# A change to a kernel

A Trainium2 kernel in raw Bass. Each change is traced through the code before it is run; then its result is given, and at the end why.

## The inputs

From the reference program:

~~~python
D_MODEL = 1024
BATCH = 1
SEQ = 512
DEPTH = 2
GRID_W = 64
CTX_LEN = 256
N_EVEN = (DEPTH + 1) // 2
N_ODD = DEPTH // 2
FOURIER_GROUPS = 4
FOURIER_DIM = 128
FOURIER_WIDTH = FOURIER_GROUPS * FOURIER_DIM
NA_HEADS = 8
NA_HEAD_DIM = 64
NA_WIDTH = NA_HEADS * NA_HEAD_DIM
NA_KH_MAX = 8
NA_KW = 16
AB_IN = FOURIER_WIDTH + 3 * NA_WIDTH
AB_OUT = FOURIER_WIDTH + NA_WIDTH
DIFF_HEADS = 8
DIFF_HEAD_DIM = 64
DIFF_V_DIM = 2 * DIFF_HEAD_DIM
DIFF_QK_WIDTH = DIFF_HEADS * 2 * DIFF_HEAD_DIM
DIFF_V_WIDTH = DIFF_HEADS * DIFF_V_DIM
ROPE_THETA = 10000.0
Q_BLOCK = 128
MLP_HIDDEN = 4 * D_MODEL
NORM_EPS = 1e-6
SUBLN_EPS = 1e-5
NEG_INF = -1e30
kernel_name = 'hybrid_fourier_natten_diffattn_dit'
_drawn_inputs = setup_inputs
def setup_inputs(seed: int = 0) -> dict:
    key = jax.random.key(seed)
    ks = jax.random.split(key, 22)
    D = D_MODEL
    def nrm(k, shape, scale):
        return jax.random.normal(k, shape, jnp.float32) * scale
    return {
        'x': nrm(ks[0], (BATCH, SEQ, D), 1.0),
        'c': nrm(ks[1], (BATCH, D), 1.0),
        'ctx': nrm(ks[2], (BATCH, CTX_LEN, D), 1.0),
        'c_ctx': nrm(ks[3], (D,), 1.0),
        'w_mod': nrm(ks[4], (DEPTH, D, 6 * D), 0.5 * D ** -0.5),
        'b_mod': nrm(ks[5], (DEPTH, 6 * D), 0.02),
        'norm_mix_g': 1.0 + nrm(ks[6], (DEPTH, D), 0.02),
        'norm_mlp_g': 1.0 + nrm(ks[7], (DEPTH, D), 0.02),
        'w_mlp_in': nrm(ks[8], (DEPTH, D, MLP_HIDDEN), D ** -0.5),
        'w_mlp_out': nrm(ks[9], (DEPTH, MLP_HIDDEN, D), MLP_HIDDEN ** -0.5),
        'w_in_ab': nrm(ks[10], (N_EVEN, D, AB_IN), D ** -0.5),
        'w_out_ab': nrm(ks[11], (N_EVEN, AB_OUT, D), AB_OUT ** -0.5),
        'na_rpb': nrm(ks[12], (N_EVEN, NA_HEADS, 2 * NA_KH_MAX - 1, 2 * NA_KW - 1), 0.1),
        'w_qkv_diff': nrm(ks[13], (N_ODD, D, 2 * DIFF_QK_WIDTH + DIFF_V_WIDTH), D ** -0.5),
        'w_out_diff': nrm(ks[14], (N_ODD, DIFF_V_WIDTH, D), DIFF_V_WIDTH ** -0.5),
        'diff_lq1': nrm(ks[15], (N_ODD, DIFF_HEAD_DIM), 0.1),
        'diff_lk1': nrm(ks[16], (N_ODD, DIFF_HEAD_DIM), 0.1),
        'diff_lq2': nrm(ks[17], (N_ODD, DIFF_HEAD_DIM), 0.1),
        'diff_lk2': nrm(ks[18], (N_ODD, DIFF_HEAD_DIM), 0.1),
        'diff_subln_g': 1.0 + nrm(ks[19], (N_ODD, DIFF_V_DIM), 0.02),
        'final_norm_g': 1.0 + nrm(ks[20], (D,), 0.02),
    }
def setup_inputs(seed=0):
    import zlib
    import numpy as np
    out = dict(_drawn_inputs(seed))
    spreads = {}
    factors = {'norm_mix_g': 8.0,
     'norm_mlp_g': 4.524,
     'na_rpb': 8.0,
     'diff_lq1': 6.785,
     'diff_lk1': 8.0,
     'diff_lq2': 7.208,
     'diff_lk2': 200.0,
     'diff_subln_g': 200.0,
     'final_norm_g': 25.963}
    for name, (base, spread) in spreads.items():
        noise = np.random.default_rng([zlib.crc32(name.encode()), seed]).standard_normal(out[name].shape)
        drawn = base * np.exp(spread * noise) if base else spread * noise
        out[name] = jnp.asarray(drawn.astype(out[name].dtype))
    for name, factor in factors.items():
        out[name] = (out[name] * factor).astype(out[name].dtype)
    return out
~~~

## The kernel

This version passes the check below. Parts that the changes do not touch are left out, as marked.

~~~python
from contextlib import ExitStack, contextmanager
import numpy as np
import concourse.bass as bass
from concourse import mybir
F32 = mybir.dt.float32
F32R = mybir.dt.float32r
ALU = mybir.AluOpType
ACT = mybir.ActivationFunctionType
AX = mybir.AxisListType
P = 128
D = 1024
KT = D // P
LAT, CTX = 512, 256
TOK = LAT + CTX
NT = TOK // P
ROWS, COLS = 8, 64
HEADS, HD = 8, 64
HID_BLOCKS = 4
# ... lines 19 to 25 stand in the diff
    FIRST[_name] = UNITS
    UNITS += _n
SLOTS = 4
AHEAD = 3
WINDOW = [0, 64, 192, 256]
VARIANT = [0, 1, 1, 2]
# ... lines 32 to 40 left out
NTILES = HPAIRS * NT
class Steps:
    def __init__(self, eng, sem):
        self.eng, self.sem, self.n = eng, sem, 0
# ... lines 45 to 49 left out
    def loop(self, count, per):
        base = self.n
        with self.eng.Fori(0, count) as i:
            self.n = base + i * per
            yield i
        self.n = base + count * per
def build(nc, t):
    ctx = ExitStack()
    with ctx:
        base = 16512
        def at(name, shape, dt, offset):
            return nc.alloc_sbuf_tensor_at(name, shape, dt, offset=offset)
        size = lambda *shape: int(np.prod(shape)) * 4
# ... lines 63 to 76 left out
        w_hi = at("w_hi", [P, SLOTS, 1024], F32R, whi_at)
        w_lo = at("w_lo", [P, SLOTS, 1024], F32R, wlo_at)
# ... lines 79 to 120 left out
        diag = at("diag", [P, NT, P], F32, scr + size(5, TOK))
        assert scr + size(6, TOK) <= mod_at
        q0 = at("q0", [P, 4, TOK], F32, x_at)
        k0 = at("k0", [P, 4, TOK], F32, x_at + size(4, TOK))
        f_hi = at("f_hi", [P, 4, TOK], F32R, rest)
        f_lo = at("f_lo", [P, 4, TOK], F32R, rest + size(4, TOK))
        y_hi, y_lo = f_hi, f_lo
# ... lines 128 to 133 stand in the diff
        v0s = at("v0s", [P, 3, 512], F32, u_at + size(NT, 512))
        pr_at = u_at + size(NT + 3, 512)
        prob0 = at("prob0", [P, 4, 512], F32, pr_at)
        pt0 = at("pt0", [P, 4, 512], F32, pr_at + size(4, 512))
        bias_at = pr_at + size(8, 512) + size(256)
        bias = at("bias", [P, 2, 2, 3, 256], F32, bias_at)
# ... lines 140 to 163 left out
        v1 = at("v1", [P, NT, D], F32, rest + size(HEADS, LAT + TOK))
# ... lines 165 to 194 left out
        ps = ctx.enter_context(nc.psum_tensor("ps", [P, 8, 512], F32))
        ones = ones_r[:].bitcast(F32)
        def sem(name):
            return ctx.enter_context(nc.semaphore(name))
# ... lines 199 to 205 left out
        lo_made = sem("lo_made")
        unit_done = sem("unit_done")
# ... lines 208 to 242 left out
        dsteps = sem("dsteps")
        f_hi_s = sem("f_hi_s")
        f_out = sem("f_out")
        qk_out = sem("qk_out")
        dft_hi_s = sem("dft_hi_s")
# ... lines 248 to 253 stand in the diff
        v0_out = sem("v0_out")
        bias_ok = sem("bias_ok")
        qh_made = sem("qh_made")
        kh_made = sem("kh_made")
        ql_made = sem("ql_made")
        kl_made = sem("kl_made")
# ... lines 260 to 306 left out
        raw_in = [sem(f"raw_in{i}") for i in range(SLOTS)]
# ... lines 308 to 327 left out
        def keys(t_):
            return [slice(LAT, TOK)] if t_ >= 4 else [slice(WINDOW[t_], WINDOW[t_] + 256), slice(LAT, TOK)]
        def span(g):
            return 512 if g % NT < 4 else 256
# ... lines 332 to 339 left out
        def xa(layer, b, i):
            return 40 * layer + 8 + 8 * b + i
        def ha(layer, b, i):
            return 32 * layer + 8 * b + i
        both = ((0, 0, LAT), (1, LAT, CTX))
# ... lines 345 to 350 stand in the diff
        PAIRS = LAT // 256
        def parts(n):
            return [(xl, 0, slice(0, LAT))] + ([(xc, 1, slice(LAT, TOK))] if n == TOK else [])
        ADDED = {1: 0, 2: 32, 3: 40, 4: 72}
        SPLIT = [6, 4, 4, 4, 4]
        WHOLE = [sum(SPLIT[:i]) for i in range(5)]
        HALF = [sum(KT - s for s in SPLIT[:i]) for i in range(5)]
        def part(i, j):
            if i < 3:
                return (xl, 0, slice(0, LAT), slice(0, LAT)) if j == 0 else (xc, 1, slice(0, CTX), slice(LAT, TOK))
            half = slice(256 * j, 256 * j + 256)
            return xl, 0, half, half
# ... lines 363 to 366 left out
        def f_pair(i):
            return 3 if i == 3 else pair_of(FIRST["f"] + i, i, True)
        block = ctx.enter_context(nc.Block())
        @block.sync
        def _(sp):
            def load_half_mod(m):
                i = mod_slot(m)[0]
                for j in range(2):
                    sl = slice(4 * j, 4 * j + 4)
                    sp.dma_start(mod_w[i][:, sl], t["w_mod"][chunk_of(m)][:, sl]).then_inc(big_in[i][j], 16)
# ... lines 377 to 382 left out
            def load_unit(u, s, first=False):
                if not first:
                    sp.wait_ge(lo_made, u - (SLOTS - 1))
                src = t["units"][bass.ds(u, 1)].rearrange("o p n -> p (o n)")
                sp.dma_start(raw[:, s], src).then_inc(raw_in[s], 16)
            def load_mod(b, j, k):
                sp.wait_ge(mod_used, 24 * b + 8 * j + k + 1)
                src = t["w_mod"][bass.ds(mod_chunk(b, j), 1), :, k, :].rearrange("o p n -> p (o n)")
                sp.dma_start(mod_ring[:, k % RING], src).then_inc(mod_in[k % RING], 16)
# ... lines 392 to 407 left out
            def load_early(m, j):
                sp.wait_ge(early_used, 2 * (m - 5) + j + 1)
                sl = slice(4 * j, 4 * j + 4)
                sp.dma_start(mod_w[2][:, sl], t["w_mod"][m][:, sl]).then_inc(big_in[2][j], 16)
            for u in range(FIRST["out0"]):
                load_unit(u + SLOTS, u % SLOTS)
                if u == FIRST["v0"]:
                    sp.wait_ge(unit_done, FIRST["v0"])
# ... lines 416 to 424 left out
            for j in range(3):
                sp.wait_ge(v0_out, j + 2)
                sp.dma_start(v0s[0:64, j], v0[64:128, j]).then_inc(shift_in[j], 16)
                sp.dma_start(v0s[64:128, j], v0[0:64, j + 1]).then_inc(shift_in[j], 16)
# ... lines 429 to 453 left out
            sp.dma_start(cosb[:], t["cos"]).then_inc(table_in, 16)
            sp.dma_start(sinb[:], t["sin"]).then_inc(table_in, 16)
# ... lines 456 to 477 left out
        def _(pool):
            def low(u, s, pieces=1):
                pool.wait_ge(hi_made, u + 1)
                for p in range(pieces):
                    sl = slice(p * (1024 // pieces), (p + 1) * (1024 // pieces))
                    ins = nc.gpsimd.tensor_tensor(w_lo[:, s, sl], raw[:, s, sl], w_hi[:, s, sl].bitcast(F32),
                                                  op=ALU.subtract)
                ins.then_inc(lo_made, 1)
# ... lines 486 to 488 left out
            def norm(i, nxt):
                if i:
                    low(nxt + AHEAD, (nxt + AHEAD) % SLOTS, 4)
                tok = part(i, 1)[3]
                for k in range(KT):
# ... lines 494 to 498 left out
                    nc.gpsimd.tensor_tensor(h_lo[:, k, tok], tmp_b[:, k % 2, tok], h_hi[:, k, tok].bitcast(F32),
                                            op=ALU.subtract).then_inc(h_made, 1)
# ... lines 501 to 533 left out
            def out_low(j):
                hp, sl = j // 3, slice(256 * (j % 3), 256 * (j % 3) + 256)
# ... lines 536 to 585 left out
            def out_square(m):
                pool.wait_ge(o1, m + 1)
                sl = slice(256 * (m % 2), 256 * (m % 2) + 256)
# ... lines 589 to 617 left out
        def _(act):
            def high(u, s, n):
                act.wait_ge(raw_in[s], n)
                if not isinstance(u, int) or u >= SLOTS:
                    act.wait_ge(unit_done, u - (SLOTS - 1))
                nc.scalar.activation(w_hi[:, s], raw[:, s], ACT.Copy).then_inc(hi_made, 1)
            def high_u(u):
                high(u, u % SLOTS, 16 * (u // SLOTS + 1))
# ... lines 626 to 637 left out
            def squares_part(i, m, j):
                x, _, cols, tok = part(i, j)
# ... lines 640 to 647 left out
                nc.scalar.activation(tmp_b[:, m % 2, tok], x[:, m, cols], ACT.Square).then_inc(sqp_made[j], 1)
            def norm_root(i, j):
                c = slice(part(i, j)[3].start // P, part(i, j)[3].stop // P)
                act.wait_ge(norm_sum, 2 * i + j + 1)
                nc.scalar.activation(stat[:, 40 + c.start:40 + c.stop], ps[:, 6 + j, 0:width(c)],
                                     ACT.Sqrt, bias=eps_c[:, 0:1], scale=1.0 / D).then_inc(norm_sqrt, 1)
            def h_high(i, j, k):
                _, v, _, tok = part(i, j)
                shift = gate(i // 2, 3 * (i % 2), v, k)
                act.wait_ge(t_made, step(i, j, k) + 1)
                if i == 1 and j == 0 and k == 4:
                    act.wait_ge(unit_done, FIRST["mlp0"])
# ... lines 660 to 663 left out
                nc.scalar.activation(h_hi[:, k, tok], tmp_a[:, k % 2, tok], ACT.Identity, bias=shift).then_inc(hh_made, 1)
# ... lines 665 to 687 left out
            def last_tail():
# ... lines 689 to 698 left out
                nc.scalar.activation(rows_last[:], ps[:, 7, 0:256], ACT.Copy).then_inc(rows_copied, 1)
            def mlp(layer):
                u0 = FIRST[f"mlp{layer}"]
                def blk(b, first, last):
                    for i in range(12 if last else 16):
# ... lines 704 to 706 left out
                        if i < 8:
                            act.wait_ge(unit_done, u + 16 * b + 1)
# ... lines 709 to 730 left out
            def half_rows(m):
                bank = mod_banks(m)[0]
# ... lines 733 to 735 left out
                nc.scalar.activation(mod_acc[:, m % 2], ps[:, bank], ACT.Copy).then_inc(half_out, 1)
# ... lines 737 to 749 left out
            high_u(0)
            half_rows(1)
            high_u(1)
            high_u(2)
# ... lines 754 to 761 left out
            high_u(3)
            for j in range(2):
                for k in range(4, KT):
                    h_high(0, j, k)
            for i in range(4):
                u = FIRST["f"] + i
# ... lines 768 to 775 stand in the diff
            act.wait_ge(table_in, 16)
            nc.scalar.activation(dft_hi[:], dft_raw[:], ACT.Copy).then_inc(dft_hi_s, 1)
            for name, dst, scale in (("q0", q0, -1.0 / 8), ("k0", k0, 1.0)):
                for i in range(4):
                    u = FIRST[name] + i
                    high_u(u + AHEAD)
                    act.wait_ge(unit_done, u + 1)
                    for bank, c0, n in even:
                        ins = nc.scalar.activation(dst[:, i, c0:c0 + n], ps[:, 2 * (u % 2) + bank, 0:n],
                                                   ACT.Copy, scale=scale)
                    ins.then_inc(qk_out, 1)
                    if u in (5, 7, 9):
# ... lines 788 to 806 stand in the diff
                if hp == 1:
                    act.wait_ge(unit_done, FIRST["out0"])
                nc.scalar.activation(q_hi[hp][:], q0[:, hp], ACT.Copy).then_inc(qh_made, 1)
            def keys_high(hp):
                nc.scalar.activation(k_hi[hp][:], k0[:, hp], ACT.Copy).then_inc(kh_made, 1)
            def bias_high(hp, v):
# ... lines 813 to 815 left out
                for i in range(2):
                    nc.scalar.activation(bias_hi[i][v][:], bias[:, hp % 2, i, v], ACT.Copy).then_inc(bh_made, 1)
# ... lines 818 to 824 left out
            def spread_rows(j):
# ... lines 826 to 828 left out
                nc.scalar.activation(o0_raw[j % 2][:], ps[:, 6 + j % 2, 256:512], ACT.Copy).then_inc(rows_out, 1)
            def out_high(j):
                act.wait_ge(od_made, j + 1)
                nc.scalar.activation(o0_hi[:, j // 3, 256 * (j % 3):256 * (j % 3) + 256], o0_raw[j % 2][:],
                                     ACT.Copy).then_inc(oh_made, 1)
            act.wait_ge(mod_done, PE_MODS)
            nc.scalar.activation(ident_r[:], ident[:], ACT.Copy).then_inc(ident_ok, 1)
# ... lines 836 to 842 left out
            act.wait_ge(unit_done, FIRST["out0"])
            for n in range(NT):
                nc.scalar.activation(v0[:, n], ps[:, V0_BANK[n]], ACT.Copy).then_inc(v0_out, 1)
# ... lines 846 to 871 left out
            for i in range(16):
# ... lines 873 to 875 left out
                if i < 8:
                    act.wait_ge(unit_done, u + 1)
                    nc.scalar.activation(k1[:, i, LAT:TOK], ps[:, 2 * (i % 3) + 1, 0:CTX], ACT.Copy).then_inc(kc_out, 1)
            def keys_high1(h):
                nc.scalar.activation(akh[h % 2][:], k1[:, h], ACT.Copy).then_inc(kh1, 1)
            for j in range(2):
                for i in range(4 - j):
                    high_u(FIRST["v1"] + 4 * j + i + AHEAD)
                if j == 0:
                    act.wait_ge(rope_done, 1)
                    act.wait_ge(unit_done, FIRST["v1"] + 4)
                    for n in range(NT):
                        nc.scalar.activation(v1[:, n, 0:512], ps[:, V1_BANK[0][n]], ACT.Copy).then_inc(v1_out, 1)
            nc.scalar.activation(stat[:, 62:63], eps_c[:, 0:1], ACT.Exp)
            act.wait_ge(unit_done, FIRST["v1"] + 6)
# ... lines 891 to 893 left out
            for n in range(0, NT, 2):
                act.wait_ge(v1_full, n + 1)
                nc.scalar.activation(v1[:, n, 512:D], ps[:, V1_BANK[1][n]], ACT.Copy).then_inc(v1_out, 1)
            def turned1(n, j):
# ... lines 898 to 901 left out
                nc.scalar.activation(aturn[m % 2][:, 3 * j:3 * j + 3, P * (n % 2):P * (n % 2) + P],
                                     turn_ps.rearrange("p (c q) -> p c q", c=3), ACT.Copy).then_inc(th1, 1)
            def out_copy(m):
                act.wait_ge(pv1, m + 1)
                nc.scalar.activation(o_raw[:, m // 2, 256 * (m % 2):256 * (m % 2) + 256], out_ps,
                                     ACT.Copy).then_inc(o1, 1)
# ... lines 908 to 919 left out
            def head_high(h):
                act.wait_ge(sub_t, h + 1)
                nc.scalar.activation(o1_hi[:, h], sub_x[:, h % 2], ACT.Copy, scale=subg[:, 1:2]).then_inc(sub_hi, 1)
# ... lines 923 to 955 left out
        def _(dve):
            st = Steps(dve, dsteps)
            V = nc.vector
            tt = V.tensor_tensor
# ... lines 960 to 995 left out
            def extract(b, j, vs, m=None):
                if m is None:
                    bank, buf = 4, mod_acc
                    dve.wait_ge(mod_rows, 4 + 3 * b + j + 1)
                    m = mod_chunk(b, j)
                else:
                    bank, buf = 6, early_acc[m % 2]
# ... lines 1003 to 1031 left out
            def sum_part(i, m, j):
                tok = part(i, j)[3]
# ... lines 1034 to 1038 left out
            def norm_root(i, j):
                c0, c1 = part(i, j)[3].start // P, part(i, j)[3].stop // P
# ... lines 1041 to 1045 left out
            def add_part(i, m, j):
                x, v, cols, _ = part(i, j)
# ... lines 1048 to 1057 left out
            def t_part(i, j, k):
                x, v, cols, tok = part(i, j)
# ... lines 1060 to 1065 left out
            def h_low(i, k):
                _, v, _, tok = part(i, 0)
# ... lines 1068 to 1124 left out
            def result(j, k):
                cols = part(4, j)[2]
                V.scalar_tensor_tensor(out=out_t[:, k, cols], in0=xl[:, k, cols], scalar=gains[:, 4, k:k + 1],
                                       in1=ps[:, 6 + j, 0:width(cols)], op0=ALU.mult, op1=ALU.mult).then_inc(out_made, 1)
            def last_tail():
                tail(4)
                sum_part(4, 5, 1)
                dve.wait_ge(lo_made, UNITS)
# ... lines 1133 to 1145 left out
            def add_x(layer, units, par, i, m, count):
                dve.wait_ge(unit_done, units)
# ... lines 1148 to 1157 left out
            def hidden(layer, b, i):
# ... lines 1159 to 1167 left out
                tt(hid_lo[:, i, 0:n], tmp_b[:, i % 2, 0:n], hid_hi[:, i, 0:n].bitcast(F32),
                   op=ALU.subtract).then_inc(hid_made, 1)
# ... lines 1170 to 1203 left out
            st.wait(V.tensor_scalar(ctmp[:], ctmp[:], 1.0, None, ALU.add))
            st.wait(V.reciprocal(ctmp[:], ctmp[:]))
            st.wait(tt(cact[:], cond[:], ctmp[:], op=ALU.mult))
            V.tensor_copy(cact_wide[:, :, 0:2], cact[:]).then_inc(cact_ok, 1)
            def half_add(m):
                dve.wait_ge(half_turned, half_index(m) + 1)
                c = chunk_of(m)
                tt(mods[:, c], ps[:, mod_banks(m)[1], 0:8].rearrange("p (c v) -> p v c", v=2),
                   b_mod[:, c].unsqueeze(1).broadcast_to([P, 2, 4]), op=ALU.add).then_inc(mod_done, 1)
            dve.wait_ge(x_in, 32)
            tt(ssum[:, 0:LAT], xl[:, 0], xl[:, 0], op=ALU.mult).then_inc(sq_made, 1)
            tt(ssum[:, LAT:TOK], xc[:, 0], xc[:, 0], op=ALU.mult).then_inc(sq_summed, 1)
# ... lines 1216 to 1219 left out
            tt(lam_t[0:HD, 0:2], lam[:, :, 0], lam[:, :, 1], op=ALU.mult).then_inc(lam_ok, 1)
            V.tensor_reduce(group_sum[:], ident[:].rearrange("p (g v) -> p v g", g=4)[:, 0:2], AX.X, ALU.add).then_inc(group_ok, 1)
# ... lines 1222 to 1229 left out
            st.wait(V.scalar_tensor_tensor(out=lam_t[:, 4:5], in0=lam_t[:, 3:4], scalar=LAM_INIT,
                                           in1=lam_t[:, 2:3], op0=ALU.subtract, op1=ALU.subtract))
# ... lines 1232 to 1234 left out
            scales(0, (0,))
            first_norm(0)
            half_add(2)
            half_add(3)
            scales(0, (1,))
            first_norm(1)
# ... lines 1241 to 1249 stand in the diff
                f_low(i)
            early_steps(4, range(4, KT))
            f_low(3)
            early_split(4)
            early_steps(5, range(2))
            dve.wait_ge(dft_hi_s, 1)
            tt(dft_lo[:], dft_raw[:], dft_hi[:].bitcast(F32), op=ALU.subtract).then_inc(dft_lo_s, 1)
            dve.wait_ge(dft_lo_s, 1)
            early_steps(5, (2, 3))
            for m in (5, 6, 7):
                half_add(m + 3)
                extract(0, 0, 2, m - 1)
                early_steps(m, range(4, KT))
                early_split(m)
                if m < 7:
# ... lines 1265 to 1284 stand in the diff
                V.tensor_reduce(stat[:, c:c + 1], ps[:, c, 0:span(g)], AX.X, ALU.min).then_inc(m_made, 1)
            def inverse(g):
                dve.wait_ge(e_made, 2 * g + 2)
                if g >= 4:
                    dve.wait_ge(pv_made, g - 3)
# ... lines 1290 to 1296 left out
            def out_scaled(j):
                dve.wait_ge(rows_out, j + 1)
                tt(o0_raw[j % 2][:], ps[:, 6 + j % 2, 0:256], o0_raw[j % 2][:], op=ALU.mult).then_inc(od_made, 1)
# ... lines 1300 to 1310 left out
            for i in range(4):
                u = FIRST["out0"] + i
# ... lines 1313 to 1323 left out
            for i in range(16):
                u = FIRST["k1"] + i
                src = ps[:, 2 * (i % 3), 0:LAT]
                dst = k1[:, i, 0:LAT] if i < 8 else q1[:, i - 8]
                f = 1.0 if i < 8 else -1.0 / 8
                dve.wait_ge(unit_done, u + 1)
                st.wait(V.stream_shuffle(rt[:, 0], src, swap))
# ... lines 1331 to 1334 left out
                st.wait(tt(dst, rt[:, 1], rt[:, 2], op=ALU.add))
            dve.sem_inc(rope_done, 1)
            for n in range(1, NT, 2):
                if n < NT - 1:
                    dve.wait_ge(v1_full, n + 1)
                else:
                    dve.wait_ge(unit_done, FIRST["out1"])
                V.tensor_copy(v1[:, n, 512:D], ps[:, V1_BANK[1][n]]).then_inc(v1_dve, 1)
# ... lines 1343 to 1353 left out
            def combine(n):
                d = 29 + 2 * (n % 3)
                V.scalar_tensor_tensor(out=aprob[:, n % 3, 0], in0=aprob[:, n % 3, 1], scalar=stat[:, d:d + 1],
                                       in1=aprob[:, n % 3, 0], op0=ALU.mult, op1=ALU.add).then_inc(a1, 1)
# ... lines 1358 to 1375 left out
            def head_scales(g):
# ... lines 1377 to 1379 left out
                tt(sub_rl[:, g], sub_r[:, 1, g], sub_rh[:, g].bitcast(F32), op=ALU.subtract).then_inc(sub_rec, 1)
            head_scales(0)
            for h in range(HEADS + 1):
                if h == 5:
                    head_scales(1)
                if h < HEADS:
# ... lines 1386 to 1388 left out
                    tt(sub_x[:, h % 2], o_raw[:, h], ps[:, 4 + h % 2], op=ALU.mult).then_inc(sub_t, 1)
                if h >= 1:
                    dve.wait_ge(sub_hi, h)
                    V.scalar_tensor_tensor(out=o1_lo[:, h - 1], in0=sub_x[:, (h - 1) % 2], scalar=subg[:, 1:2],
                                           in1=o1_hi[:, h - 1].bitcast(F32), op0=ALU.mult,
                                           op1=ALU.subtract).then_inc(sub_lo, 1)
# ... lines 1395 to 1404 left out
        def _(pe):
            mm = nc.tensor.matmul
            def three(out, a, b, start, stop, last=None):
                mm(out, a[0], b[1], start=start, stop=False)
                mm(out, a[1], b[0], start=False, stop=False)
                return mm(out, a[0], b[0], start=False, stop=stop)
            def unit(u, s, par, hi, lo, chunks, k_wait=None):
                pe.wait_ge(lo_made, u + 1)
# ... lines 1413 to 1419 left out
                ins.then_inc(unit_done, 1)
            def unit_pair(u, s, par, hi, lo, chunks, second_free, k_wait):
                order = [(0, 0), (0, 1), (1, 0), (1, 1)] + [(j, k) for k in range(2, 6) for j in range(2)]
                for j, k in order + [(0, 6), (0, 7), (1, 6), (1, 7)]:
                    if k == 0:
                        if j:
                            second_free()
                        pe.wait_ge(lo_made, u + j + 1)
# ... lines 1428 to 1444 left out
            def norm_sums(i, j):
                tok = part(i, j)[3]
# ... lines 1447 to 1451 left out
            def norm_spread(i, j):
                tok = part(i, j)[3]
# ... lines 1454 to 1456 left out
            def tail(i, u, hi, lo, after_first=None):
                def half(m, j):
                    s, tok = (u + m) % SLOTS, part(i, j)[3]
# ... lines 1460 to 1483 left out
            def first_three(i, u, pairs):
                order = [(0, 0), (0, 1), (1, 0), (1, 1), (0, 2), (1, 2), (0, 3), (1, 3)]
# ... lines 1486 to 1488 left out
                for p in range(2):
                    tok = part(i, p)[3]
                    bank, col = (p, 0) if i < 3 else (0, tok.start)
# ... lines 1492 to 1509 left out
            def head_three(p, steps):
                tok = part(0, p)[3]
                for j, k in steps:
                    u = FIRST["f"] + j
                    if p == 0 and k == 0:
                        pe.wait_ge(lo_made, u + 1)
# ... lines 1516 to 1519 left out
                    if p and k == KT - 1:
                        ins.then_inc(unit_done, 1)
            def values(u, j, start, stop, banks_free=None, order=range(NT), banks=V_BANK, full=None):
                s = u % SLOTS
                pe.wait_ge(lo_made, u + 1)
                for n in order:
                    if banks_free:
                        banks_free(n)
                    for kk in range(2):
                        k = 2 * j + kk
                        ins = three(ps[:, banks[n]], (h_hi[:, k, P * n:P * n + P], h_lo[:, k, P * n:P * n + P]),
                                    (w_hi[:, s, 512 * kk:512 * kk + 512], w_lo[:, s, 512 * kk:512 * kk + 512]),
                                    start and kk == 0, stop and kk == 1)
                    if full and n < NT - 1:
                        ins.then_inc(full, 1)
                ins.then_inc(unit_done, 1)
# ... lines 1536 to 1642 left out
            for i in range(12):
# ... lines 1644 to 1646 left out
                elif i >= 6:
                    pe.wait_ge(qk_out, i - 5)
                if i < 3:
                    continue
                unit(u, u % SLOTS, f_pair(i) if i == 3 else u % 2, *h_t, even)
                if i == 4:
                    half_turn(8)
                elif i in (6, 8, 10):
# ... lines 1655 to 1657 left out
                if i in (5, 6, 8, 10):
                    early_mm(2 + i // 2)
                if i == 3:
                    pe.wait_ge(f_out, 3)
                    half_mm(8)
                elif i in (5, 7, 9):
# ... lines 1664 to 1712 stand in the diff
                    pe.wait_ge(ql_made, hp + 1)
                    pe.wait_ge(kl_made, hp + 1)
                if g >= 2:
                    pe.wait_ge(e_made, 2 * (g - 2) + 2)
                elif g == 1:
                    pe.wait_ge(v0_out, 4)
                tok = slice(P * t_, P * t_ + P)
# ... lines 1720 to 1726 left out
                for j, ks in enumerate(keys(t_)):
                    for n, (a, b) in enumerate(((q_lo, k_hi), (q_hi, k_lo), (q_hi, k_hi))):
                        for i in range(2):
                            ins = mm(ps[:, 2 * (g % 2) + i, 256 * j:256 * j + 256], a[hp][64 * i:64 * i + 64, tok],
# ... lines 1731 to 1743 left out
            def weigh(g):
# ... lines 1745 to 1747 left out
                if g == 0:
                    pe.wait_ge(v0_out, NT)
# ... lines 1750 to 1756 left out
                lat = {0: (v0[:, 0], v0[:, 1]), 1: (v0s[:, 0], v0s[:, 1]), 2: (v0s[:, 1], v0s[:, 2]),
                       3: (v0[:, 2], v0[:, 3])}
                vs = (lat[t_] if t_ < 4 else ()) + (v0[:, 4], v0[:, 5])
                c0 = P * (g % 2)
# ... lines 1761 to 1810 left out
            def scores1(n):
# ... lines 1812 to 1817 left out
                elif n == 0:
                    pe.wait_ge(v1_out, NT + 1)
                else:
                    pe.wait_ge(v1_out, NT + 2)
                    pe.wait_ge(v1_dve, 2)
                tok = slice(P * (n % 4), P * (n % 4) + P)
# ... lines 1824 to 1842 left out
            def turn1(n, j):
# ... lines 1844 to 1847 left out
                else:
                    pe.wait_ge(v1_out, NT + 3)
# ... lines 1850 to 1922 left out
            unit_pair(u, u % SLOTS, u % 2, *o_t, both[:1], lambda: None, head_wait)
            for i in range(2, 4):
                u = FIRST["out1"] + i
                pe.wait_ge(x_added, 40 + i - 1)
                unit(u, u % SLOTS, u % 2, *o_t, both[:1])
# ... lines 1928 to 1930 left out
def _order():
    t = np.arange(LAT)
    return (t % ROWS) * COLS + t // ROWS
def _stationary(w):
    n = w.shape[1] // P
    return w.reshape(KT, P, n, P).transpose(2, 1, 0, 3).reshape(n, P, D)
def _moving(w):
    n = w.shape[1] // 512
    return w.reshape(4, 2, P, n, 512).transpose(3, 0, 2, 1, 4).reshape(4 * n, P, D)
def _mlp(w_in, w_out):
    u = []
    for b in range(HID_BLOCKS):
        u += [_stationary(w_in[:, D * b:D * b + D]), _stationary(w_out[D * b:D * b + D])]
    return u
def _dft(n, order, scale):
    a = 2 * np.pi * (np.outer(order, order) % n) / n
# ... lines 1947 to 1955 stand in the diff
    freq = np.float32(10000.0) ** (-np.arange(nf, dtype=np.float32) / np.float32(nf))
    ang = np.zeros((P, LAT), np.float32)
    sign = np.zeros((P, 1), np.float32)
    for p in range(P):
        pos = order // COLS if p % 64 < 32 else order % COLS
        ang[p] = pos.astype(np.float32) * freq[p % nf]
        sign[p] = -1.0 if p % 32 < nf else 1.0
    cos = np.cos(ang.astype(np.float64)).astype(np.float32)
    sin = (np.sin(ang.astype(np.float64)) * sign).astype(np.float32)
    mask = np.zeros((P, 3, 32), np.float32)
    for v, qt in ((0, 0), (1, 1), (2, 3)):
        col = 16 * qt + np.arange(P) // ROWS
        start = np.clip(col - 8, 0, COLS - 16)
        key = WINDOW[qt] // ROWS + np.arange(32)
        ok = (key[None] >= start[:, None]) & (key[None] < start[:, None] + 16)
        mask[:, v] = np.where(ok, 0.0, -NEG)
    oneh = np.zeros((P, HEADS - 1, 32), np.float32)
# ... lines 1973 to 1975 left out
    return units, dict(dft128=dft128, cos=cos, sin=sin, mask=mask, ident=np.eye(P, dtype=np.float32),
                       oneh=oneh)
def _bias(rpb):
    q = np.arange(P)
    k = np.arange(256)
    out = []
    for v, qt in ((0, 0), (1, 1), (2, 3)):
        qc, qr = 16 * qt + q // ROWS, q % ROWS
        kc, kr = WINDOW[qt] // ROWS + k // ROWS, k % ROWS
        dr = kr[None] - qr[:, None] + 7
        dc = np.clip(kc[None] - qc[:, None], -15, 15) + 15
        out.append(rpb[:, dr, dc])
    return np.stack(out, axis=2)
# ... lines 1989 to 1991 left out
def _layout(i):
    order = _order()
    tables, d = _tables()
    w_ab, w_qkv = i["w_in_ab"][0], i["w_qkv_diff"][0]
    units = ([_stationary(w_ab[:, :1536])] + [tables] + [_moving(w_ab[:, 1536:])] + [_stationary(i["w_out_ab"][0])]
# ... lines 1997 to 2025 left out
~~~

## The check

Each version is built for the chip and then run in the instruction-level simulator with its race detector on. The run must end, and the outputs must be finite and agree with the reference within bounds. A version can fail by a data race, a semaphore race, a deadlock, NaN or inf, wrong values, a read of memory that it has not written, or a refusal by the build. The simulator fills memory that was never written with NaN and refuses most reads of bytes that still belong to an earlier tile.

## Change 1, to the kernel above

~~~diff
--- before.py
+++ after.py
@@ -19,7 +19,7 @@
 EPS, SUB_EPS = 1e-6, 1e-5
 LAM_INIT = 0.8 - 0.6 * float(np.exp(-0.3))
 NEG = -1e30
-STAGES = [("f", 4), ("q0", 4), ("k0", 4), ("dft", 5), ("v0", 4), ("out0", 8), ("mlp0", 64),
+STAGES = [("f", 4), ("q0", 4), ("k0", 4), ("dft", 3), ("v0", 4), ("out0", 8), ("mlp0", 64),
           ("k1", 8), ("q1", 8), ("v1", 8), ("out1", 8), ("mlp1", 64)]
 FIRST, UNITS = {}, 0
 for _name, _n in STAGES:
@@ -128,6 +128,7 @@
         u_at = rest + 2 * size(4, TOK)
         u_hi = at("u_hi", [P, NT, 4, 256], F32R, u_at)
         u_lo = at("u_lo", [P, NT, 4, 256], F32R, u_at + size(NT, 4, 256))
+        u_sum = at("u_sum", [P, NT, 4, 256], F32, u_at + size(NT, 4, 256))
         dft_raw = at("dft_raw", [P, 256], F32, mod_at)
         assert u_at + 2 * size(NT, 4, 256) <= mod_at + size(RING, 512)
         v0 = at("v0", [P, NT, 512], F32, u_at)
@@ -248,6 +249,8 @@
         dft_lo_s = sem("dft_lo_s")
         u_mm = sem("u_mm")
         u_hi_s = sem("u_hi_s")
+        u_copy_s = sem("u_copy_s")
+        u_sum_s = sem("u_sum_s")
         u_lo_s = sem("u_lo_s")
         y_hi_s = sem("y_hi_s")
         y_lo_s = sem("y_lo_s")
@@ -345,6 +348,25 @@
         EVEN = TOK // 2
         even = ((0, 0, EVEN), (1, EVEN, EVEN))
         V_BANK = [0, 1, 2, 3, 6, 7]
+        def fold(p):
+            return p // 2, p % 2
+        def f_parts(i):
+            for bank, c0, n in both if i < 3 else even:
+                lat = max(0, min(LAT, c0 + n) - c0)
+                if lat:
+                    yield bank, 0, lat, (lambda buf, c0=c0, n=lat: buf[:, i, 0:LAT].rearrange(
+                        "p (s q r) -> p q s r", s=2, r=4)[:, c0 // ROWS:(c0 + n) // ROWS])
+                if lat < n:
+                    yield bank, lat, n - lat, lambda buf, c0=c0 + lat, n=n - lat: buf[:, i, c0:c0 + n]
+        def f_ps(i, bank, c0, n):
+            src = ps[:, 2 * f_pair(i) + bank, c0:c0 + n]
+            return src.rearrange("p (q s r) -> p q s r", s=2, r=4) if bank == 0 or c0 == 0 and i == 3 else src
+        def u_pair(buf, n, g):
+            return buf[:, n, 2 * g:2 * g + 2].rearrange("p g c -> p (g c)")
+        def y_half(buf, g, e):
+            return buf[:, g, 0:LAT].rearrange("p (c two r) -> p c two r", two=2, r=ROWS)[:, :, e]
+        def y_ps(g, e):
+            return ps[:, 2 * e + g // 2, 256 * (g % 2):256 * (g % 2) + 256].rearrange("p (c r) -> p c r", r=ROWS)
         V0_BANK = [4, 5, 2, 3, 6, 7]
         V1_BANK = [V_BANK, [2, 3, 4, 5, 6, 7]]
         NORM_TOK = [TOK, TOK, TOK, LAT, LAT]
@@ -768,8 +790,8 @@
                 if i:
                     high_u(u + AHEAD)
                 act.wait_ge(unit_done, u + 1)
-                for bank, c0, n in both if i < 3 else even:
-                    ins = nc.scalar.activation(f_hi[:, i, c0:c0 + n], ps[:, 2 * f_pair(i) + bank, 0:n], ACT.Copy)
+                for bank, c0, n, cols in f_parts(i):
+                    ins = nc.scalar.activation(cols(f_hi), f_ps(i, bank, c0, n), ACT.Copy)
                 ins.then_inc(f_hi_s, 1)
                 if i == 3:
                     half_rows(8)
@@ -788,19 +810,31 @@
                         half_rows((u + 13) // 2)
             act.wait_ge(dft_lo_s, 1)
             act.wait_ge(mod_done, PE_MODS)
-            for n in range(2 * NT):
-                act.wait_ge(u_mm, n + 1)
-                nc.scalar.activation(u_hi[:, n // 2, 2 * (n % 2):2 * (n % 2) + 2].rearrange("p g c -> p (g c)"),
-                                     ps[:, V_BANK[n % 6]], ACT.Copy).then_inc(u_hi_s, 1)
-            for i in range(5):
-                high_u(FIRST["dft"] + i + AHEAD)
-            for g in range(4):
-                act.wait_ge(unit_done, FIRST["dft"] + 4)
-                nc.scalar.activation(y_hi[:, g, 0:LAT], ps[:, g], ACT.Copy).then_inc(y_hi_s, 1)
+            for m in range(4):
+                act.wait_ge(u_mm, m + 1)
+                nc.scalar.activation(u_pair(u_hi, 4 + m // 2, m % 2), ps[:, V_BANK[m]], ACT.Copy).then_inc(u_hi_s, 1)
+            for p in range(5):
+                if p < 4:
+                    g, half = fold(p)
+                    act.wait_ge(u_mm, 5 + 2 * p)
+                    nc.scalar.activation(u_pair(u_sum, 2 * half + 1, g), ps[:, V_BANK[(4 + 2 * p) % 6]],
+                                         ACT.Copy).then_inc(u_copy_s, 1)
+                if p:
+                    g, half = fold(p - 1)
+                    for e in range(2):
+                        act.wait_ge(u_sum_s, 2 * p - 1 + e)
+                        nc.scalar.activation(u_pair(u_hi, 2 * half + e, g), u_pair(u_sum, 2 * half + e, g),
+                                             ACT.Copy).then_inc(u_hi_s, 1)
+            high_u(FIRST["dft"] + AHEAD)
             for g in range(2):
-                act.wait_ge(unit_done, FIRST["dft"] + 5)
+                act.wait_ge(unit_done, FIRST["dft"] + 1)
                 nc.scalar.activation(y_hi[:, 2 * g:2 * g + 2, LAT:TOK],
-                                     ps[:, 6 + g].rearrange("p (g c) -> p g c", g=2), ACT.Copy).then_inc(y_hi_s, 1)
+                                     ps[:, 4 + g].rearrange("p (g c) -> p g c", g=2), ACT.Copy).then_inc(y_hi_s, 1)
+            for e in range(2):
+                high_u(FIRST["dft"] + 1 + e + AHEAD)
+                for g in range(4):
+                    act.wait_ge(unit_done, FIRST["dft"] + 2 + e)
+                    nc.scalar.activation(y_half(y_hi, g, e), y_ps(g, e), ACT.Copy).then_inc(y_hi_s, 1)
             for i in range(2):
                 high_u(FIRST["v0"] + i + AHEAD)
             def queries_high(hp):
@@ -1241,9 +1275,8 @@
             def f_low(i):
                 u = FIRST["f"] + i
                 dve.wait_ge(f_hi_s, i + 1)
-                for bank, c0, n in both if i < 3 else even:
-                    ins = tt(f_lo[:, i, c0:c0 + n], ps[:, 2 * f_pair(i) + bank, 0:n],
-                             f_hi[:, i, c0:c0 + n].bitcast(F32), op=ALU.subtract)
+                for bank, c0, n, cols in f_parts(i):
+                    ins = tt(cols(f_lo), f_ps(i, bank, c0, n), cols(f_hi).bitcast(F32), op=ALU.subtract)
                 ins.then_inc(f_out, 1)
             early_steps(4, range(4))
             for i in range(3):
@@ -1265,20 +1298,35 @@
                     early_steps(m + 1, range(4))
             half_add(11)
             extract(0, 0, 2, 7)
-            for n in range(2 * NT):
-                sl = slice(2 * (n % 2), 2 * (n % 2) + 2)
-                dve.wait_ge(u_hi_s, n + 1)
-                tt(u_lo[:, n // 2, sl].rearrange("p g c -> p (g c)"), ps[:, V_BANK[n % 6]],
-                   u_hi[:, n // 2, sl].rearrange("p g c -> p (g c)").bitcast(F32), op=ALU.subtract).then_inc(u_lo_s, 1)
+            for m in range(4):
+                dve.wait_ge(u_hi_s, m + 1)
+                tt(u_pair(u_lo, 4 + m // 2, m % 2), ps[:, V_BANK[m]], u_pair(u_hi, 4 + m // 2, m % 2).bitcast(F32),
+                   op=ALU.subtract).then_inc(u_lo_s, 1)
+            for p in range(5):
+                if p < 4:
+                    g, half = fold(p)
+                    dve.wait_ge(u_copy_s, p + 1)
+                    dve.wait_ge(u_mm, 6 + 2 * p)
+                    for e in range(2):
+                        tt(u_pair(u_sum, 2 * half + e, g), u_pair(u_sum, 2 * half + 1, g), ps[:, V_BANK[(5 + 2 * p) % 6]],
+                           op=ALU.subtract if e else ALU.add).then_inc(u_sum_s, 1)
+                if p:
+                    g, half = fold(p - 1)
+                    for e in range(2):
+                        dve.wait_ge(u_hi_s, 3 + 2 * p + e)
+                        tt(u_pair(u_lo, 2 * half + e, g), u_pair(u_sum, 2 * half + e, g),
+                           u_pair(u_hi, 2 * half + e, g).bitcast(F32), op=ALU.subtract).then_inc(u_lo_s, 1)
             scales(1)
-            for g in range(4):
-                dve.wait_ge(y_hi_s, g + 1)
-                tt(y_lo[:, g, 0:LAT], ps[:, g], y_hi[:, g, 0:LAT].bitcast(F32), op=ALU.subtract).then_inc(y_lo_s, 1)
             for g in range(2):
-                dve.wait_ge(y_hi_s, 5 + g)
+                dve.wait_ge(y_hi_s, 1 + g)
                 sl = slice(2 * g, 2 * g + 2)
-                tt(y_lo[:, sl, LAT:TOK], ps[:, 6 + g].rearrange("p (g c) -> p g c", g=2),
+                tt(y_lo[:, sl, LAT:TOK], ps[:, 4 + g].rearrange("p (g c) -> p g c", g=2),
                    y_hi[:, sl, LAT:TOK].bitcast(F32), op=ALU.subtract).then_inc(y_lo_s, 1)
+            for e in range(2):
+                for g in range(4):
+                    dve.wait_ge(y_hi_s, 3 + 4 * e + g)
+                    tt(y_half(y_lo, g, e), y_ps(g, e), y_half(y_hi, g, e).bitcast(F32),
+                       op=ALU.subtract).then_inc(y_lo_s, 1)
             def least(g, i):
                 dve.wait_ge(s_made, 2 * g + i + 1)
                 c = 2 * (g % 2) + i
@@ -1664,49 +1712,62 @@
                     half_mm((i + 13) // 2)
             pe.wait_ge(f_out, 4)
             pe.wait_ge(dft_lo_s, 1)
-            for n in range(2 * NT):
-                tok = slice(P * (n // 2), P * (n // 2) + P)
-                if n in (0, 2):
-                    pe.wait_ge(qk_out, 8 if n else 7)
-                if n == 4:
+            def spectrum(m):
+                if m in (0, 2):
+                    pe.wait_ge(qk_out, 8 if m else 7)
+                if m == 4:
                     pe.wait_ge(mod_done, PE_MODS)
-                if n >= 6:
-                    pe.wait_ge(u_lo_s, n - 5)
+                if m >= 10:
+                    pe.wait_ge(u_sum_s, 2)
+                elif m >= 6:
+                    pe.wait_ge(u_lo_s, m - 5)
+                p, side = divmod(m - 4, 2)
+                pair, half = fold(p) if m >= 4 else (m % 2, 0)
+                def tokens(buf, g):
+                    if m < 4:
+                        return buf[:, g, P * (4 + m // 2):P * (5 + m // 2)]
+                    c0 = 256 * side + P * half
+                    return buf[:, g, c0:c0 + P]
                 for j in range(2):
-                    g = 2 * (n % 2) + j
-                    ins = three(ps[:, V_BANK[n % 6], 256 * j:256 * j + 256], (f_hi[:, g, tok], f_lo[:, g, tok]),
+                    g = 2 * pair + j
+                    ins = three(ps[:, V_BANK[m % 6], 256 * j:256 * j + 256], (tokens(f_hi, g), tokens(f_lo, g)),
                                 (dft_hi[:], dft_lo[:]), True, True)
                 ins.then_inc(u_mm, 1)
-            for i in range(4):
-                u = FIRST["dft"] + i
-                s = u % SLOTS
-                pe.wait_ge(lo_made, u + 1)
-                for g in range(4):
-                    c = slice(P * (i // 2), P * (i // 2) + P)
-                    if i == 0:
-                        pe.wait_ge(u_lo_s, 7 + g)
-                    for j in range(2):
-                        n = 2 * (i % 2) + j
-                        ins = three(ps[:, g], (u_hi[:, n, g, c], u_lo[:, n, g, c]),
-                                    (w_hi[:, s, 512 * j:512 * j + 512], w_lo[:, s, 512 * j:512 * j + 512]),
-                                    i == 0 and j == 0, i == 3 and j == 1)
-                ins.then_inc(unit_done, 1)
-            u = FIRST["dft"] + 4
+            for m in range(2 * NT):
+                spectrum(m)
+            u = FIRST["dft"]
             s = u % SLOTS
             pe.wait_ge(lo_made, u + 1)
-            pe.wait_ge(u_lo_s, 2 * NT)
+            pe.wait_ge(u_lo_s, 4)
             for g in range(4):
                 for j in range(4):
                     c = slice(P * (j // 2), P * (j // 2) + P)
                     n = 4 + j % 2
-                    ins = three(ps[:, 6 + g // 2, 256 * (g % 2):256 * (g % 2) + 256], (u_hi[:, n, g, c], u_lo[:, n, g, c]),
+                    ins = three(ps[:, 4 + g // 2, 256 * (g % 2):256 * (g % 2) + 256], (u_hi[:, n, g, c], u_lo[:, n, g, c]),
                                 (w_hi[:, s, 256 * j:256 * j + 256], w_lo[:, s, 256 * j:256 * j + 256]), j == 0, j == 3)
             ins.then_inc(unit_done, 1)
+            for e in range(2):
+                u = FIRST["dft"] + 1 + e
+                s = u % SLOTS
+                pe.wait_ge(lo_made, u + 1)
+                for g in range(4):
+                    if e == 0 and g % 2 == 0:
+                        pe.wait_ge(u_lo_s, 7 + 2 * g)
+                    elif g == 0:
+                        pe.wait_ge(u_lo_s, 2 * NT)
+                    for j in range(4):
+                        c = slice(P * (j // 2), P * (j // 2) + P)
+                        n = 2 * (j % 2) + e
+                        ins = three(ps[:, 2 * e + g // 2, 256 * (g % 2):256 * (g % 2) + 256],
+                                    (u_hi[:, n, g, c], u_lo[:, n, g, c]),
+                                    (w_hi[:, s, 256 * j:256 * j + 256], w_lo[:, s, 256 * j:256 * j + 256]), j == 0, j == 3)
+                ins.then_inc(unit_done, 1)
             def y_free(n):
-                if n >= 2:
-                    pe.wait_ge(y_lo_s, n + 1)
+                if n < 4:
+                    pe.wait_ge(y_lo_s, (1, 2, 8, 10)[n])
             for i in range(4):
-                values(FIRST["v0"] + i, i, i == 0, i == 3, y_free if i == 0 else None, banks=V0_BANK)
+                values(FIRST["v0"] + i, i, i == 0, i == 3, None if i else y_free, range(NT) if i else (0, 1, 4, 5, 2, 3),
+                       V0_BANK)
             def scores(g):
                 hp, t_ = g // NT, g % NT
                 if t_ == 0:
@@ -1947,9 +2008,13 @@
     return np.stack([np.cos(a), -np.sin(a)]) * scale
 def _tables():
     order = _order()
-    cs = _dft(LAT, order, (LAT * P) ** -0.5).reshape(2, 2, 2, P, LAT).transpose(0, 1, 3, 2, 4).reshape(4, P, D)
+    rows = order.reshape(2, 32, ROWS)[:, :, 0:4].reshape(2, P)
+    cols = order.reshape(32, 2, ROWS).transpose(1, 0, 2).reshape(2, 256)
+    turns = 2 * np.pi * (rows[None, :, :, None] * cols[:, None, None, :] % LAT) / LAT
+    cs = np.stack([np.cos(turns), -np.sin(turns)], 1) * (LAT * P) ** -0.5
+    cs = cs.transpose(0, 3, 1, 2, 4).reshape(2, P, D)
     cc = _dft(CTX, np.arange(CTX), (CTX * P) ** -0.5).reshape(4, P, CTX).transpose(1, 0, 2).reshape(1, P, D)
-    units = np.concatenate([cs, cc]).astype(np.float32)
+    units = np.concatenate([cc, cs]).astype(np.float32)
     a = 2 * np.pi * (np.outer(np.arange(P), np.arange(P)) % P) / P
     dft128 = np.concatenate([np.cos(a), np.sin(a)], axis=1).astype(np.float32)
     nf = HD // 4
~~~

### Trace

1. Hunks.
- STAGES: "dft" 5 to 3 units, later FIRST values drop by 2.
- New `u_sum`, F32, at the address of `u_lo` (F32R).
- New semaphores `u_copy_s`, `u_sum_s`.
- Helpers `fold`, `f_parts`, `f_ps`, `u_pair`, `y_half`, `y_ps`.
- ACT: permuted `f_hi` write; u copies; y copies from banks 4,5 and 0..3.
- DVE: `f_low`; sum and difference into `u_sum`; `u_lo`; `y_lo`.
- PE: `spectrum(m)`; context DFT into banks 4,5; latent DFT into banks 0..3; `y_free`, order of `values`.
- `_tables`: new `cs`, `cc` first.

2. Slots. FIRST: dft 12, v0 15, out0 19, mlp0 27 (formerly 17, 21, 29). Printed loads use `u % SLOTS` and `16 * (u // SLOTS + 1)`, which follow u. ACT calls `high_u` 15, 16, 17, then `FIRST["v0"] + i + AHEAD` = 18, 19: no gap. `high_u(15)` needs `unit_done` 12, reached before the spectrum; 16 needs 13, 17 needs 14, both met by the y waits before them. The loops at lines 392-407 and the mlp bodies, which may depend on FIRST modulo SLOTS, are left out.

3. `f_parts`. For i<3: bank 0 yields the latent view, q 0..64, shape [64,2,4], and `f_ps` rearranges 512 columns alike. Bank 1 has lat 0 and yields columns 512:768, `f_ps` with c0=0, i<3, bank 1: plain. For i=3: bank 0 gives q 0..48, 384 columns. Bank 1 gives lat = 128, q 48..64, rearranged because `c0 == 0 and i == 3`; then (1, 128, 256) to columns 512:768, plain. Shapes agree, three free dims. `then_inc` sits on the last instruction of a FIFO queue.

4. Mathematics. Token t = 8q+4s+r has grid position (4s+r)·64+q, so s=1 adds 256. It is stored at 256s+4q+r. `c0 = 256 * side + P * half` selects s = side, q in 32·half..+32. `rows[half]` = `order.reshape(2, 32, ROWS)[:, :, 0:4]` is the s=0 position in the same order. The factor for +256 is (-1)^k; k = r·64+c has the parity of c. `cols[e]` holds c = 2c'+e in order (c', r), matching `y_half`. `cs` is [e, p, cs, half, col], so j = 2·cs+half; PE uses `c` from `j // 2` and `n = 2 * (j % 2) + e`. Consistent. Slot 2·half+1 holds A (side 0); e=0 writes A+B to 2·half, e=1 writes A−B in place. The first reads and the second reads and overwrites the same bytes in place on one engine, a write after a read with no wait between them.

5. Spectrum banks. V_BANK[m%6] for m=0..11: 0,1,2,3,6,7,0,1,2,3,6,7. Pair p uses A = m 4+2p, B = m 5+2p; ACT waits `u_mm` 5+2p, DVE 6+2p: right.
- m=6..9 reuse banks 0..3 after `u_lo_s` 1..4, the context lows, each behind `u_hi_s` m+1.
- m=10, 11 reuse 6, 7 after `u_sum_s` 2: both p=0 operations, behind `u_copy_s` 1. Closed.
- ACT reads A's bank, DVE B's: never the same bank.

6. Counts. `u_sum_s` for pair p: 2p+1, 2p+2. ACT at trip p waits `2 * p - 1 + e` = 2(p−1)+1+e. `u_hi_s` for pair p−1: 4+2(p−1)+1+e = 3+2p+e, as DVE waits. `u_lo_s` for pair q: 5+2q+e, last 12 = 2·NT. Each has one incrementing engine. Deadlock: DVE trip 1 needs `u_mm` 8, which needs `u_lo_s` 2, already given; trip 3 needs `u_mm` 12, needing `u_sum_s` 2. No cycle.

7. Does aliasing of `u_sum` and `u_lo` collide? Regions per pair: (n 0,1; g-pair 0), (n 2,3; 0), (n 0,1; 1), (n 2,3; 1): disjoint. DVE overwrites a region under `u_lo` after `u_hi_s`, that is after ACT's read of `u_sum` there, and that chain passes through `u_sum_s`, ordering DVE's own earlier write. PE reads under `u_lo` after that write. ACT's first `u_sum` write follows the same `dft_lo_s` and `mod_done` waits as its `u_hi` writes. Closed. One doubt for the build: bytes that an F32R matmul operand occupies are also written as F32 under another name; the Trainium skill does not say whether that is refused, so nothing rests on it.

8. Context DFT into banks 4, 5. PE has waited `mod_done` PE_MODS at m=4 and `u_lo_s` 4. Does DVE still read bank 4 or 5? `half_add(11)` and `extract(0, 0, 2, 7)` precede the u block on DVE, so `u_lo_s` covers them; `scales(1)` is left out. Groups g=0,1 share bank 4 in sequence, g=0 finished before g=1's start flag clears bits only.

9. Latent DFT, e=0, banks 0, 1. g=0 waits `u_lo_s` 7: pair 0 e=0 is 5, pair 1 e=0 is 7, so n=0,2 are ready for g=0,1. Bank 0 held A of pair 1, copied before DVE's trip 1. g=2 waits 7+4 = 11: pair 3 e=0. Bank 1 held B of pair 1, read in trip 1, before low 7. e=1, g=0: the `if` fails on e, the `elif` waits 12, covering banks 2, 3 (pair 2) and all lows. Closed.

10. y evacuation. PE writes `ps[:, 2 * e + g // 2, 256 * (g % 2):...]`: g=0 and g=1 share a bank, as do g=2 and g=3. ACT reads `y_ps(g, e)` for g=0..3 with only `unit_done` waits, met once per e. DVE reads `y_ps(g, e)` after `y_hi_s` 3+4e+g. For e=0: ACT copies g=0 from bank 0, columns 0:256, `y_hi_s` becomes 3. DVE then reads bank 0, columns 0:256, while ACT proceeds at once to g=1, bank 0, columns 256:512, all 128 partitions. No wait on `y_lo_s` stands in ACT's loop, and DVE's wait of 3 does not cover ACT's g=1 copy. The Trainium skill, "PSUM — Partial Sum Buffer", states that two engines on one bank and quadrant at once collide, ScalarE read against VectorE read included, on disjoint columns too. The removed code gave each g its own bank (`ps[:, g]`), and the context copies take a whole bank per instruction, so this overlap is new. It repeats for g=2/3 in bank 1 and for e=1 in banks 2, 3.

11. `y_hi` aliases `f_hi`; writes follow `unit_done` 13, after all spectrum matmuls in PE order. `values` with `V0_BANK` [4,5,2,3,6,7]: n=0,1 wait `y_lo_s` 1, 2; n=4,5 use banks 6, 7, last read by pair 3, covered by `u_lo_s` 12; n=2 waits 8 (e=1, g=1 is 3+4+1), n=3 waits 10. Closed. `y_lo_s` now totals 10 instead of 6; some of the waits before the out0 units and some later uses of banks 0, 1 lie in lines left out.

12. Weighing. Values, counts and PE bank reuse close. The first open fault is step 10: ACT's read of bank 0 for g=1 and DVE's read of bank 0 for g=0 are unordered under the semaphores on every schedule. The forecast is a PSUM bank conflict reported as a data race at the latent y evacuation.

Verdict before the run: it fails with a data race (chance of passing: 30 in 100).

### Result

The version failed with a data race.

~~~text
PsumBankConflict: PSUM bank conflict (core 0): DVE READ(ps) and the earlier Activation READ(ps) both use PSUM bank 0, partitions 0-31, and nothing orders them: the earlier instruction is Activation instruction #114 and engine DVE is only synchronized with Activation instructions through #113.
Prior Instruction I-1906 : ACT Activation wait:S[unit_done]>=14 out=[dt.float32r@f_hi_94_set+768:[[3072, 128], [16, 32], [1, 8]]] in=[dt.float32@ps_set+256:[[4096, 128], [1, 256]], 0, 1, 0] func=ActivationFunctionType.Copy  update:S[y_hi_s]++1
Current Instruction I-4007 : DVE TensorTensor wait:S[y_hi_s]>=3 out=[dt.float32r@f_lo_95_set:[[3072, 128], [16, 32], [1, 8]]] in=[dt.float32@ps_set:[[4096, 128], [1, 256]], dt.float32@f_hi_94_set:[[3072, 128], [16, 32], [1, 8]]] op=AluOpType.subtract  update:S[y_lo_s]++1
~~~

## Trying a fix

Step 10 found it. Activation #114 (I-1906, `ps_set+256`) is the copy for `g` = 1; I-4007 waits only for `y_hi_s` 3, the copy for `g` = 0. DVE must wait for the pair's odd copy; ACT can then keep running ahead without a new wait.

~~~diff
--- before.py
+++ after.py
@@ -1325,5 +1325,5 @@
             for e in range(2):
                 for g in range(4):
-                    dve.wait_ge(y_hi_s, 3 + 4 * e + g)
+                    dve.wait_ge(y_hi_s, 3 + 4 * e + (g | 1))
                     tt(y_half(y_lo, g, e), y_ps(g, e), y_half(y_hi, g, e).bitcast(F32),
                        op=ALU.subtract).then_inc(y_lo_s, 1)
~~~

The waits become 4, 4, 6, 6 and 8, 8, 10, 10, so DVE opens a bank only after both ACT copies from it. ACT never waits for `y_lo_s` there, so no cycle arises, and the last wait equals the total of 10. `y_lo_s` keeps its order and total, hence `y_free` holds. The remaining risk is a second fault in left-out loops whose slots shift with the two removed units. Chance of passing: 77 in 100.

The patched version passed the check.

The run confirms that the new wait orders the reads and that no second fault stops the check; the patched version was not run on a chip. The patch cures the fault: DVE enters each bank after both ACT copies from it. It gives up the overlap of DVE's even-`g` subtraction with ACT's odd-`g` copy, which was the conflict itself. An ACT wait on `y_lo_s` before each odd copy would also order the pair.

## Why change 1 failed

The rule comes from the Trainium skill, "PSUM — Partial Sum Buffer": two engines on one bank and quadrant at once collide, read against read and disjoint columns included. Before the change each latent group had its own bank, `ps[:, g]`, so a wait per group covered the whole bank.

A chip would be harmed when the reads overlap: the page reports a collision error and mostly wrong data for colliding readers (not run on a chip here).

The trace in hindsight. Step 10 decided it and holds.

The repeats it named in banks 1, 2 and 3 were not reached in the failing run; the repaired wait covers them. The doubt in step 7, F32 `u_sum` over F32R `u_lo`, is settled for the build: the patched version keeps the alias and passes. Steps 2, 8 and 11 rested partly on left-out lines (the load and mlp loops, `scales(1)`, some of the waits before the out0 units); the patched version leaves those unchanged, which settles them for the check only.

To carry over. When a change packs two outputs into one PSUM bank, check every pair of accesses by two different engines to the same bank and quadrant, reads and disjoint columns included. A chain of waits must order each pair, in one direction or the other. A wait that covers only the same columns is not enough.
